# A change to a kernel

A Trainium2 kernel in raw Bass. Each change is traced through the code before it is run; then its result is given, and at the end why.

## The inputs

From the reference program:

~~~python
D_MODEL = 1024
BATCH = 1
SEQ = 256
DEPTH = 1
GRID_W = 64
CTX_LEN = 256
S5_WIDTH = 512
S5_GROUP = 16
S5_GROUPS = S5_WIDTH // S5_GROUP
S5_STATE = 64
SGU_WIDTH = 512
SGU_GROUPS = 8
SGU_GROUP_DIM = SGU_WIDTH // SGU_GROUPS
CHUNK = 128
FFN_HIDDEN = 2816
CONV_K = 3
N_BRANCH = 2
IN_WIDTH = S5_WIDTH + 2 * SGU_WIDTH + N_BRANCH * D_MODEL
N_MOD = 6
EPS = 1e-6
DT_MIN = 1e-3
DT_MAX = 1e-1
kernel_name = 'hybrid_s5_sgu_convffn_block'
~~~

The reference program's inputs, by name, type and shape:

~~~text
x: float32 [1, 256, 1024]
c: float32 [1, 1024]
ctx: float32 [1, 256, 1024]
c_ctx: float32 [1024]
w_ada: float32 [1, 1024, 6144]
b_ada: float32 [1, 6144]
g_mix: float32 [1, 1024]
w_in: float32 [1, 1024, 3584]
s5_a_re: float32 [1, 2, 32, 64]
s5_a_im: float32 [1, 2, 32, 64]
s5_log_step: float32 [1, 2, 32]
s5_b_re: float32 [1, 2, 32, 64, 16]
s5_b_im: float32 [1, 2, 32, 64, 16]
s5_c_re: float32 [1, 2, 32, 16, 64]
s5_c_im: float32 [1, 2, 32, 16, 64]
s5_d: float32 [1, 512]
s5_w_glu: float32 [1, 512, 512]
s5_b_glu: float32 [1, 512]
sgu_ln_g: float32 [1, 512]
sgu_ln_b: float32 [1, 512]
sgu_w: float32 [1, 8, 128, 128]
sgu_b: float32 [1, 8, 128]
w_proj_a: float32 [1, 512, 1024]
w_proj_b: float32 [1, 512, 1024]
b_gate: float32 [1, 2048]
w_out: float32 [1, 1024, 1024]
g_ffn: float32 [1, 1024]
w_up: float32 [1, 1024, 5632]
conv_w: float32 [1, 3, 3, 5632]
conv_b: float32 [1, 5632]
w_down: float32 [1, 2816, 1024]
g_final: float32 [1024]
~~~

## The kernel

This version passes the check below. Parts that the changes do not touch are left out, as marked.

~~~python
from contextlib import ExitStack
import numpy as np
import concourse.bass as bass
from concourse import mybir
F32 = mybir.dt.float32
ALU = mybir.AluOpType
ACT = mybir.ActivationFunctionType
P = 128
D = 1024
KD = D // P
TOK = 256
GRID_W = 64
GRID_H = TOK // GRID_W
S5W = 512
# ... lines 15 to 20 stand in the diff
FFN = 2816
KF = FFN // P
NMOD = 6
EPS = 1e-6
TWO_PI = 2.0 * np.pi
ROUND_MAGIC = 12582912.0
RING = 4
# ... lines 28 to 34 stand in the diff
UNITS = U_OUT + 8
BLK = 8
USLOTS = 11
UP_ROUNDS = KF // USLOTS
# ... lines 39 to 45 stand in the diff
DP = 2 * PAIRS
S5RAW = DP * 2 + DP * H * 4
def build(nc, x_t, ctx_t, pk, s5raw, log_step, early_w, ring_w, up_w, ln, sgu_w, sgu_b, out):
    with ExitStack() as ctx:
        def sb(name, n):
            return ctx.enter_context(nc.sbuf_tensor(name, [P, n], F32))
        def sem(name):
            return ctx.enter_context(nc.semaphore(name))
        bank = [ctx.enter_context(nc.psum_tensor(f"bank{i}", [P, 512], F32)) for i in range(8)]
# ... lines 55 to 58 left out
        ca = ca_region.rearrange("p (r c e h) -> p r c e h", r=2, c=DP, e=T + 1)
# ... lines 60 to 62 left out
        m_toep = m_region.rearrange("p (g m) -> p g m", g=G)
# ... lines 64 to 67 left out
        e_chunk = e_region.rearrange("p (s c) -> p s c", s=2 * CH)
        up_ring = s5_region[:, 0:USLOTS * UNIT].rearrange("p (s n) -> p s n", s=USLOTS)
        x_region = sb("x_region", KD * TOK)
        x_sb = x_region[:, :].rearrange("p (k t) -> p k t", k=KD)
        carry = x_region[:, :].rearrange("p (c s) -> p c s", c=2 * DP)
# ... lines 73 to 79 stand in the diff
        conv = ctx_region[:, 1024:2048].rearrange("p (b n) -> p b n", b=2)
        h_all = sb("h_all", KD * 2 * TOK)[:, :].rearrange("p (k t) -> p k t", k=KD)
        h_x = h_all[:, :, TOK:2 * TOK]
        merged = h_x
# ... lines 84 to 86 left out
        u_x = sb("u_x", 1024)
        y_gelu = u_x[:, :].rearrange("p (m t) -> p m t", m=KS)
        ring_region = sb("ring_region", RING * UNIT)
        ring = ring_region[:, :].rearrange("p (s n) -> p s n", s=RING)
# ... lines 91 to 95 left out
        merge_tmp = sb("merge_tmp", 2 * TOK)[:, :].rearrange("p (b t) -> p b t", b=2)
# ... lines 97 to 99 left out
        squares = z_region[:, 1024:2048].rearrange("p (b n) -> p b n", b=2)
        y_b = z_u
        wide_same, wide_cross = z_region[:, 1024:1536], z_region[:, 1536:2048]
        y_a = z_region[:, 1024:2048].rearrange("p (m t) -> p m t", m=KS)
        entering = merge_tmp.rearrange("p b t -> p (b t)")[:, 0:(BLK - 1) * 2 * DP].rearrange("p (b c) -> p b c", c=2 * DP)
# ... lines 105 to 111 stand in the diff
        scale2 = sb("scale2", KD)
        ones = sb("ones", P)
        ident = sb("ident", P)
        power = sb("power", 2 * (T + 1) * DP)[:, :].rearrange("p (r e c) -> p r e c", r=2, e=T + 1)
        a_raw = sb("a_raw", 3 * DP)
# ... lines 117 to 119 left out
        k_sb = m_region[:, 0:KS * LAGS * H]
        def par(name):
            a, b = _PK[name]
            return pk_sb[:, a:b]
        early = [gate_region[:, k * UNIT:(k + 1) * UNIT] for k in range(2)] + \
# ... lines 125 to 131 stand in the diff
        s_unit = sem("unit_multiplied")
        s_up = [sem(f"up_loaded{i}") for i in range(USLOTS)]
        s_up_used = sem("up_used")
        s_const, s_pad = sem("constants_set"), sem("pad_zeroed")
        s_sq, s_sq_used = sem("squares_ready"), sem("squares_used")
# ... lines 137 to 142 stand in the diff
        s_wsrc, s_tr, s_win = sem("w_src_ready"), sem("transposed"), sem("w_in_evacuated")
        s_ux = sem("u_x_copied")
        s_bpad, s_ca = sem("b_pad_ready"), sem("ca_ready")
        s_u_ps, s_uf, s_u_out, s_uchunk = sem("u_in_psum"), sem("u_feat_ready"), sem("u_stored"), sem("u_chunk_loaded")
        s_z = sem("z_ready")
        s_v_ps, s_v, s_vn = sem("v_in_psum"), sem("v_gelu_ready"), sem("v_normed")
        s_ln = sem("gating_params_loaded")
        s_sgu_ps, s_yb = sem("sgu_in_psum"), sem("y_b_ready")
        s_k_ps, s_k, s_k_out, s_m = sem("k_in_psum"), sem("k_evacuated"), sem("k_stored"), sem("m_loaded")
# ... lines 152 to 158 stand in the diff
        s_xr = sem("x_reloaded")
        s_x1 = sem("x1_ready")
        s_norm2, s_h2 = sem("normed2_ready"), sem("h2_ready")
        s_up_ps, s_upsb, s_conv = sem("up_in_psum"), sem("up_evacuated"), sem("conv_tap")
        s_silu, s_act = sem("silu_ready"), sem("ffn_act_ready")
        s_dn_ps, s_x2, s_fin, s_stored = sem("down_in_psum"), sem("x2_ready"), sem("final_ready"), sem("out_stored")
        s_dve = sem("dve_chain")
        s_pool = sem("pool_chain")
        s_lnvar, s_lnstd = sem("ln_variance_ready"), sem("ln_deviation_ready")
# ... lines 168 to 171 left out
        def ring_ready(pe, u):
            pe.wait_ge(s_ring[u % RING], 16 * (u // RING + 1))
        @block.sync
        def _(sp):
# ... lines 176 to 187 left out
            with sp.Fori(2, full) as i:
                for s in range(RING):
                    sp.wait_ge(s_unit, i * RING + (s - RING + 1))
                    sp.dma_start(ring[:, s, :], ring_w[bass.ds(i * RING + s, 1)].rearrange("a p n -> p (a n)")).then_inc(s_ring[s], 16)
            for u in range(full * RING, UNITS):
                sp.wait_ge(s_unit, u - RING + 1)
                sp.dma_start(ring[:, u % RING, :], ring_w[u]).then_inc(s_ring[u % RING], 16)
            sp.wait_ge(s_y8_ps, 2)
            for s in range(USLOTS):
                sp.dma_start(up_ring[:, s, :], up_w[s]).then_inc(s_up[s], 16)
            with sp.Fori(1, UP_ROUNDS + 1) as r:
                for s in range(USLOTS):
                    sp.wait_ge(s_up_used, r * USLOTS + (s - USLOTS + 1))
                    sp.dma_start(up_ring[:, s, :], up_w[bass.ds(r * USLOTS + s, 1)].rearrange("a p n -> p (a n)")).then_inc(s_up[s], 16)
            for m in range(KD):
                sp.wait_ge(s_fin, m + 1)
                sp.dma_start(out[:, m, :], x_sb[:, m, :]).then_inc(s_stored, 16)
            sp.wait_ge(s_stored, 16 * KD)
# ... lines 206 to 211 stand in the diff
                               pattern=[[-1, P]], channel_multiplier=1).then_inc(s_const, 1)
            pool.memset(b_pad, 0.0).then_inc(s_pad, 1)
            pool.dma_start(sgu_b_sb[0:64, :, :], sgu_b[0:1].partition_broadcast(64)).then_inc(s_ln, 16)
            pool.dma_start(sgu_b_sb[64:128, :, :], sgu_b[1:2].partition_broadcast(64)).then_inc(s_ln, 16)
            pool.wait_ge(s_unit, U_V)
            pool.dma_start(ln_sb, ln.partition_broadcast(P)).then_inc(s_ln, 16)
            pool.dma_start(sgu_w_sb, sgu_w).then_inc(s_ln, 16)
            pool.wait_ge(s_y8_ps, 2)
            pool.dma_start(x_region[:, :], x_t).then_inc(s_xr, 16)
            pool.sem_inc(s_act, 2)
            with pool.Fori(0, KF // 2) as i:
                for b in range(2):
                    pool.wait_ge(s_silu, i * 2 + (b + 1))
                    pool.tensor_tensor(ffn_act[:, bass.ds(i * 2 + b, 1), :].rearrange("p a t -> p (a t)"), silu_sb[:, b, :],
                                       conv[:, b, TOK:2 * TOK], ALU.mult).then_inc(s_act, 1)
        @block.tensor
        def _(pe):
# ... lines 229 to 251 stand in the diff
                    if k == 0 and m % 2 == 0:
                        ring_ready(pe, U_INU + m // 2)
                    mx = pe.matmul(bank[m][:, :], ring[:, U_INU + m // 2, ((m % 2) * KD + k) * P:((m % 2) * KD + k + 1) * P],
# ... lines 255 to 265 stand in the diff
                for r in range(2):
                    pe.wait_ge(s_wsrc, 2 * d + r + 1)
                    for q0 in range(0, PAIRS, 4):
                        if job >= 2:
                            pe.wait_ge(s_win, job - 1)
                        for q in range(4):
                            mx = pe.transpose(bank[4 + job % 2][:, q * P:(q + 1) * P],
                                              w_src[:, d, r, q0 + q].rearrange("p t h -> p (t h)"), ident[:, :])
                        mx.then_inc(s_tr, 1)
                        job += 1
            n_tr = job
            pe.wait_ge(s_mod1, KD)
            for half in range(2):
                u = U_V + half
                ring_ready(pe, u)
                for c in range(2):
                    for kk in range(KD // 2):
                        k = half * (KD // 2) + kk
                        mx = pe.matmul(bank[6 + c][:, :], h_x[:, k, c * P:(c + 1) * P], ring[:, u % RING, kk * 512:(kk + 1) * 512],
# ... lines 285 to 289 left out
            for i in range(2):
                u = U_ZU + i
                ring_ready(pe, u)
                for mm in range(2):
                    for k in range(KD):
                        mx = pe.matmul(bank[4 + i][:, mm * TOK:(mm + 1) * TOK], ring[:, u % RING, (mm * KD + k) * P:(mm * KD + k + 1) * P],
# ... lines 296 to 300 left out
            for q in range(PAIRS):
                m, row = q // 4, 32 * (q % 4)
                base = (m % 2) * LAGS * H
                for d, e0, j0 in ((1, 1, 0), (0, 0, T - 1)):
                    for r in range(2):
                        mx = pe.matmul(bank[6 + m // 2][row:row + 32, base + j0 * H:base + (j0 + T) * H],
# ... lines 307 to 312 left out
            for job in range(8):
# ... lines 314 to 318 left out
                for q in range(q0, q0 + 8):
                    for g2 in range(2):
# ... lines 321 to 323 left out
                        mx = pe.matmul(bank[job % 4][g2 * N:(g2 + 1) * N, (q - q0) * 2 * CH:(q - q0 + 1) * 2 * CH],
                                       w_in_s5[:, d, r, q, g2 * N:(g2 + 1) * N], rhs, start=True, stop=True)
                mx.then_inc(s_e_ps, 1)
# ... lines 327 to 329 left out
            for j in range(4):
                for g2 in range(2):
                    for c in range(2):
                        mx = pe.matmul(bank[6 + j // 2][g2 * 64:(g2 + 1) * 64, (j % 2) * TOK + c * P:(j % 2) * TOK + (c + 1) * P],
                                       v_tok[:, c, (2 * j + g2) * 64:(2 * j + g2 + 1) * 64], sgu_w_sb[:, j, g2 * P:(g2 + 1) * P],
# ... lines 335 to 384 stand in the diff
            pe.wait_ge(s_yb, 4)
            for m in range(KS):
                for k in range(KS):
                    mx = pe.matmul(bank[(2, 6)[m // 2]][:, (m % 2) * TOK:(m % 2 + 1) * TOK],
                                   ring[:, U_GLU % RING, (m * KS + k) * P:(m * KS + k + 1) * P], y_gelu[:, k, :],
                                   start=(k == 0), stop=(k == KS - 1))
# ... lines 391 to 406 stand in the diff
                for half, (u, src) in enumerate(((ub, y_b), (ua, y_a))):
                    if m == 0 and half == 1:
                        pe.wait_ge(s_ya, KS)
                    for k in range(KS):
                        mx = pe.matmul(dst[:, (1 - half) * TOK:(2 - half) * TOK], ring[:, u % RING, ((m % 4) * KS + k) * P:((m % 4) * KS + k + 1) * P],
                                       src[:, k, :], start=(k == 0), stop=(k == KS - 1))
# ... lines 413 to 425 stand in the diff
                    pe.wait_ge(s_mg, KD)
                for mm in range(2):
                    for k in range(KD):
# ... lines 429 to 434 stand in the diff
                          stop=(k == KD - 1)).then_inc(s_sq_used, 1)
            pe.wait_ge(s_h2, KD)
            with pe.Fori(0, UP_ROUNDS) as r:
                for s in range(USLOTS):
                    pe.wait_ge(s_up[s], r * 16 + 16)
                    pe.wait_ge(s_upsb, r * USLOTS + max(1, s - 1))
                    for half in range(2):
                        for k in range(KD):
                            mx = pe.matmul(bank[s % 3][:, half * TOK:(half + 1) * TOK], up_ring[:, s, (half * KD + k) * P:(half * KD + k + 1) * P],
                                           h2[:, k, :], start=(k == 0), stop=(k == KD - 1))
                    mx.then_inc(s_up_used, 1)
            pe.wait_ge(s_h2, KD)
            for k in range(KF):
# ... lines 448 to 451 left out
                for m in range(KD):
                    mx = pe.matmul(bank[4 + m // 2][:, (m % 2) * TOK:(m % 2 + 1) * TOK],
                                   up_ring[:, s, (k % 2) * D + m * P:(k % 2) * D + (m + 1) * P], ffn_act[:, k, :],
                                   start=(k == 0 and m % 2 == 0), stop=(k == KF - 1), skip_group_check=True)
                    if k == KF - 1 and m % 2 == 1:
                        mx.then_inc(s_dn_ps, 1)
            for k in range(KD):
                pe.wait_ge(s_sq, 2 * KD + k + 1)
                pe.matmul(bank[3][:, 0:TOK], ones[:, :], squares[:, k % 2, 0:TOK], start=(k == 0),
                          stop=(k == KD - 1)).then_inc(s_sq_used, 1)
        @block.scalar
        def _(act):
            act.sem_inc(s_gate, 1)
            act.sem_inc(s_upsb, 1)
            act.dma_start(pk_sb[:, :], pk).then_inc(s_pk, 16)
            act.dma_start(a_raw[:, 0:2 * DP], s5raw[:, 0:2 * DP]).then_inc(s_raw, 16)
            for g2 in range(2):
# ... lines 469 to 474 stand in the diff
            act.activation(small[:, 2 * DP:3 * DP], small[:, DP:2 * DP], ACT.Exp).then_inc(s_trig, 1)
            act.wait_ge(s_trig_in, 2)
# ... lines 477 to 499 stand in the diff
                act.wait_ge(s_uf, m + 1)
                act.dma_start(u_dram[m].rearrange("p t c -> p (t c)"), u_feat[:, m, :, :].rearrange("p t c -> p (t c)")).then_inc(s_u_out, 16)
            act.wait_ge(s_ada_ps, KD)
            job = 0
            for d in range(2):
                for r in range(2):
                    for q0 in range(0, PAIRS, 4):
                        act.wait_ge(s_tr, job + 1)
                        act.activation(w_in_s5[:, d, r, q0:q0 + 4, :].rearrange("p q m -> p (q m)"), bank[4 + job % 2][:, :],
                                       ACT.Copy).then_inc(s_win, 1)
                        job += 1
                        if job == 4:
                            act.wait_ge(s_u_out, 16 * KS)
                            for tau in range(T):
                                act.dma_start(u_chunk[tau * H:(tau + 1) * H, :, :],
                                              u_dram[:, :, tau, :].rearrange("m (g h) c -> h (m g) c", h=H)).then_inc(s_uchunk, 16)
# ... lines 516 to 521 left out
            for c in range(2):
                act.wait_ge(s_lnvar, c + 1)
                act.activation(bn[:, 18 + c:19 + c], bn[:, 16 + c:17 + c], ACT.Sqrt).then_inc(s_lnstd, 1)
            for b in range(2):
                act.wait_ge(s_k_ps, b + 1)
                act.activation(k_sb[:, 2 * b * LAGS * H:(2 * b + 2) * LAGS * H], bank[6 + b][:, 0:2 * LAGS * H], ACT.Copy).then_inc(s_k, 1)
            act.wait_ge(s_k, 2)
            act.dma_start(k_dram[:].rearrange("m p n -> p m n"), k_sb[:, :].rearrange("p (m n) -> p m n", m=KS)).then_inc(s_k_out, 16)
            for job in range(8):
# ... lines 531 to 533 left out
                act.activation(e_chunk[:, :, col:col + 8].rearrange("p s c -> p c s"), bank[job % 4][:, :].rearrange("p (c s) -> p c s", c=8),
                               ACT.Copy).then_inc(s_e, 1)
            act.wait_ge(s_k_out, 16)
            for tau in range(T):
                act.dma_start(m_toep[tau * H:(tau + 1) * H, :, :],
                              k_dram[:, :, (T - 1 - tau) * H:(2 * T - 1 - tau) * H].rearrange("m (g h) n -> h (m g) n", h=H)).then_inc(s_m, 16)
            act.wait_ge(s_ux, 1)
# ... lines 541 to 546 stand in the diff
                                       ACT.Sigmoid, bias=par("b_gate")[:, bass.ds(m, 1)]).then_inc(s_gate, 1)
            with act.Fori(0, PART1) as i:
# ... lines 549 to 570 stand in the diff
                    act.wait_ge(s_sq_used, KD + k - 1)
                act.activation(squares[:, k % 2, 0:TOK], x_sb[:, k, :], ACT.Square).then_inc(s_sq, 1)
            act.wait_ge(s_sq_used, 2 * KD)
            act.activation(rstd[:, 0:TOK], bank[6][:, 0:TOK], ACT.Sqrt, scale=1.0 / D, bias=EPS).then_inc(s_std, 1)
            act.wait_ge(s_scale2, 1)
            for k in range(KD):
                act.wait_ge(s_norm2, k + 1)
                act.activation(h2[:, k, :], h2[:, k, :], ACT.Identity, scale=scale2[:, k:k + 1],
                               bias=mod2[:, KD + k:KD + k + 1]).then_inc(s_h2, 1)
            for j in range(KF + 1):
                if j < KF:
# ... lines 582 to 584 left out
                    act.activation(up_sb[:, j % 2, :], bank[(j % USLOTS) % 3][:, :], ACT.Copy).then_inc(s_upsb, 1)
# ... lines 586 to 595 left out
            act.wait_ge(s_sq_used, 3 * KD)
            act.activation(rstd[:, 0:TOK], bank[3][:, 0:TOK], ACT.Sqrt, scale=1.0 / D, bias=EPS).then_inc(s_std, 1)
        @block.vector
        def _(dve):
            count = [0]
            def mark(ins):
                count[0] += 1
                ins.then_inc(s_dve, 1)
            def settle():
                dve.wait_ge(s_dve, count[0])
            def tt(o, a, b, op):
                mark(dve.tensor_tensor(o, a, b, op))
            def ts(o, a, s1, s2, op0, op1=None):
                mark(dve.tensor_scalar(o, a, s1, s2, op0, op1) if op1 is not None else dve.tensor_scalar(o, a, s1, None, op0))
            def col(i):
                return small[:, i * DP:(i + 1) * DP]
# ... lines 612 to 617 stand in the diff
            tt(phase, aim, dt, ALU.mult)
            settle()
            ts(turns, phase, 1.0 / TWO_PI, None, ALU.mult)
            settle()
            ts(t0, turns, ROUND_MAGIC, ROUND_MAGIC, ALU.add, ALU.subtract)
            rest, parts = TWO_PI, []
            for _ in range(3):
                e = np.floor(np.log2(rest))
                part = np.floor(rest / 2.0 ** (e - 7)) * 2.0 ** (e - 7)
# ... lines 627 to 695 left out
            def w_source(d, r):
# ... lines 697 to 703 left out
                dve.tensor_tensor(w_src[:, d, r], w_src[:, d, r], s_big, ALU.add if r else ALU.subtract).then_inc(s_wsrc, 1)
                dve.wait_ge(s_wsrc, 2 * d + r + 1)
            dve.wait_ge(s_pad, 1)
            for g2 in range(2):
                rows = slice(g2 * N, (g2 + 1) * N)
                for r in range(2):
                    ins = dve.tensor_copy(b_pad[rows, r, :, g2, :], b_bar[rows, r])
                    if (g2, r) == (1, 1):
                        ins.then_inc(s_bpad, 1)
# ... lines 713 to 715 left out
            dve.wait_ge(s_std, 1)
            mark(dve.reciprocal(rstd[:, :], rstd[:, :]))
            settle()
# ... lines 719 to 726 stand in the diff
                if k % 2 == 1:
                    w_source(k // 4, (k // 2) % 2)
            dve.wait_ge(s_tr, 16)
            E1 = T + 1
# ... lines 731 to 803 left out
            enter = entering.rearrange("p b (r c) -> p b r c", r=2)
# ... lines 805 to 808 left out
            for b in range(1, BLK - 1):
                tt(n_s, q8, enter[:, b - 1], ALU.mult)
                tt(n_c[:, ::-1, :], cross[:, BLK - 1], enter[:, b - 1], ALU.mult)
                dve.wait_ge(s_dve, count[0] - 1)
# ... lines 813 to 817 left out
            first = 2 * CH // BLK // 2
            carry4 = carry.rearrange("p (r c) s -> p r c s", r=2)
            qj = power[:, 0, 0:NJ, :].rearrange("p j c -> p c j").unsqueeze(1).broadcast_to([P, 2, DP, NJ])
            xj = cross[:, 0:NJ].rearrange("p j r c -> p r c j")
            for b in range(CH // BLK):
                h_in = enter[:, first + b - 1].unsqueeze(3).broadcast_to([P, 2, DP, NJ])
# ... lines 824 to 842 stand in the diff
                    dve.wait_ge(s_z, 2)
                t = merge_tmp[:, j % 2, :]
                tt(t.rearrange("p (c q) -> p c q", c=2), bank[6 + j // 2][:, (j % 2) * TOK:(j % 2 + 1) * TOK].rearrange("p (c q) -> p c q", c=2),
                   sgu_b_sb[:, j, :].unsqueeze(1).broadcast_to([P, 2, P]), ALU.add)
# ... lines 847 to 864 stand in the diff
                tt(t[1], src[:, TOK:2 * TOK], gates[:, KD + m, :], ALU.mult)
                settle()
                dve.tensor_tensor(merged[:, m, :], t[0], t[1], ALU.add).then_inc(s_mg, 1)
                dve.wait_ge(s_mg, m + 1)
            dve.wait_ge(s_xr, 16)
# ... lines 870 to 876 stand in the diff
                    dve.scalar_tensor_tensor(out=scale2[:, :], in0=mod2[:, 2 * KD:3 * KD], scalar=1.0, in1=par("g_ffn"), op0=ALU.add,
                                             op1=ALU.mult).then_inc(s_scale2, 1)
                dve.wait_ge(s_unit, U_OUT + 2 * (m // 2) + 2)
                dve.scalar_tensor_tensor(out=x_sb[:, m, :], in0=bank[OUT_BANK[m // 2]][:, (m % 2) * TOK:(m % 2 + 1) * TOK], scalar=mod2[:, m:m + 1],
                                         in1=x_sb[:, m, :], op0=ALU.mult, op1=ALU.add).then_inc(s_x1, 1)
            dve.wait_ge(s_x1, KD)
            dve.wait_ge(s_std, 2)
            mark(dve.reciprocal(rstd[:, 0:TOK], rstd[:, 0:TOK]))
            settle()
            for k in range(KD):
                dve.tensor_tensor(h2[:, k, :], x_sb[:, k, :], rstd[:, 0:TOK], ALU.mult).then_inc(s_norm2, 1)
            taps = [(dy, dx) for dy in (-1, 0, 1) for dx in (-1, 0, 1) if (dy, dx) != (0, 0)]
            cw = par("conv_w").rearrange("p (m k) -> p m k", k=9)
            with dve.Fori(0, KF // 2) as i:
                for b in range(2):
# ... lines 892 to 895 left out
                    dst = [conv[:, b, half * TOK:(half + 1) * TOK] for half in range(2)]
                    tile = [bass.ds(i * 2 + (b + KF * half), 1) for half in range(2)]
                    for half in range(2):
                        dve.tensor_scalar(dst[half], src[half], cw[:, tile[half], 4], par("conv_b")[:, tile[half]],
                                          ALU.mult, ALU.add).then_inc(s_conv, 1)
# ... lines 901 to 930 left out
def kernel(**inputs):
    import concourse.bacc as bacc
    from concourse.bass_utils import run_bass_kernel_spmd
    a = {k: np.asarray(v) for k, v in inputs.items()}
    w_in, w_ada, w_up = a["w_in"][0], a["w_ada"][0], a["w_up"][0]
    ada1 = _tiles(w_ada[:, :2 * D].reshape(D, 2, KD, P).transpose(0, 2, 1, 3).reshape(D, 2 * D), 2)
    ada = _tiles(w_ada[:, 2 * D:], 2)
# ... lines 938 to 953 stand in the diff
    c_re, c_im = (a[n][0].transpose(0, 1, 3, 2) for n in ("s5_c_re", "s5_c_im"))
    s5raw = np.concatenate([per_state(v) for v in (a["s5_a_re"][0], a["s5_a_im"][0], a["s5_b_re"][0], a["s5_b_im"][0], c_re, c_im)], axis=1)
    log_step = a["s5_log_step"][0].reshape(2, PAIRS, 2).transpose(2, 0, 1).reshape(2, DP)
# ... lines 957 to 972 left out
~~~

## The check

Each version is built for the chip and then run in the instruction-level simulator with its race detector on. The run must end, and the outputs must be finite and agree with the reference within bounds. A version can fail by a data race, a semaphore race, a deadlock, NaN or inf, wrong values, a read of memory that it has not written, or a refusal by the build. The simulator fills memory that was never written with NaN and refuses most reads of bytes that still belong to an earlier tile.

## Change 1, to the kernel above

~~~diff
--- before.py
+++ after.py
@@ -15,6 +15,8 @@
 KS = S5W // P
 G, H, N = 32, 16, 64
 PAIRS = G // 2
+CT = 32
+NCT = P // CT
 T = 8
 CH = TOK // T
 LAGS = 2 * T - 1
@@ -28,7 +30,7 @@
 UNIT = 2048
 U_INU, U_ADA1, U_V, U_ZU, U_LOOP = 0, 2, 4, 6, 8
 LOOPS = 4
-PART1 = 3
+PART1, PART2 = 2, 1
 U_GLU = U_LOOP + 4 * LOOPS
 U_PROJ = U_GLU + 1
 U_OUT = U_PROJ + 8
@@ -39,7 +41,7 @@
 _PK = {}
 _at = 0
 for _name, _w in [("c", KD), ("c_ctx", KD), ("b_ada", NMOD * KD), ("g_mix", KD), ("g_ffn", KD), ("g_final", KD),
-                  ("b_gate", 2 * KD), ("b_glu", KS), ("s5_d", KS), ("conv_b", 2 * KF), ("conv_w", 2 * KF * 9)]:
+                  ("b_gate", 2 * KD), ("b_glu", KS), ("s5_d", KS), ("conv_b", 2 * KF), ("pick", 2), ("conv_w", 2 * KF * 9)]:
     _PK[_name] = (_at, _at + _w)
     _at += _w
 PKW = _at
@@ -73,7 +75,7 @@
         ctx_region = sb("ctx_region", KD * TOK)
         ctx_sb = ctx_region[:, :].rearrange("p (k t) -> p k t", k=KD)
         u_chunk = ctx_region[:, :].rearrange("p (g c) -> p g c", g=G)
-        y_chunk = ctx_region[:, 0:1024]
+        y_tok = ctx_region[:, 0:1024]
         y_feat = ctx_region[:, 1024:2048].rearrange("p (m t c) -> p m t c", m=KS, t=T)
         glu_gate = ctx_region[:, 0:1024].rearrange("p (m t) -> p m t", m=KS)
         up_sb = ctx_region[:, 0:1024].rearrange("p (b n) -> p b n", b=2)
@@ -105,7 +107,10 @@
         sgu_b_sb = sb("sgu_b_sb", 512)[:, :].rearrange("p (j q) -> p j q", j=4)
         rstd = sb("rstd", 512)
         pk_sb = sb("pk_sb", PKW)
-        c_silu = sb("c_silu", 2 * KD)[:, :].rearrange("p (k v) -> p k v", k=KD)
+        c_pad = sb("c_pad", KD * CT)[:, :].rearrange("p (k v) -> p k v", k=KD)
+        c_silu = c_pad[:, :, 0:2]
+        rows1 = merge_tmp
+        rows2 = rstd[:, :].rearrange("p (b t) -> p b t", b=2)
         mod1 = sb("mod1", 4 * KD)[:, :].rearrange("p (k a v) -> p k a v", a=2, v=2)
         scale1 = sb("scale1", 2 * KD)[:, :].rearrange("p (k v) -> p k v", v=2)
         mod2 = sb("mod2", 4 * KD)
@@ -125,7 +130,6 @@
                 [s5_region[:, k * UNIT:(k + 1) * UNIT] for k in range(4)] + [ring[:, 2, :], ring[:, 3, :]]
         u_dram = nc.dram_tensor("u_scratch", [KS, P, T, 2 * CH], F32)
         k_dram = nc.dram_tensor("k_scratch", [KS, P, LAGS * H], F32)
-        y_dram = nc.dram_tensor("y_scratch", [KS, P, T, CH], F32)
         s_pk, s_raw, s_x, s_ctx = sem("pk_loaded"), sem("s5_raw_loaded"), sem("x_loaded"), sem("ctx_loaded")
         s_ls = sem("log_step_loaded")
         s_ring = [sem(f"ring_loaded{i}") for i in range(RING)]
@@ -137,6 +141,9 @@
         s_stat, s_std, s_rstd = sem("stat_summed"), sem("std_ready"), sem("rstd_ready")
         s_csilu = sem("c_silu_ready")
         s_early = [sem(f"early_unit_loaded{k}") for k in range(6)]
+        s_cpad = sem("c_pad_zeroed")
+        s_sqx = sem("squares_of_x_ready")
+        s_rows, s_pick = sem("modulation_rows_ready"), sem("modulation_in_psum")
         s_ada_ps, s_mod1, s_scale1 = sem("ada_in_psum"), sem("mod1_ready"), sem("scale1_ready")
         s_norm, s_h = sem("normed_ready"), sem("h_ready")
         s_trig_in, s_trig = sem("trig_args_ready"), sem("act_exp_sin_done")
@@ -152,7 +159,7 @@
         s_e_ps, s_e, s_scan = sem("e_in_psum"), sem("e_evacuated"), sem("scan_step")
         s_gate = sem("gate_ready")
         s_mod2, s_scale2 = sem("mod2_ready"), sem("scale2_ready")
-        s_y8_ps, s_y8, s_y_out, s_yf = sem("y_chunk_in_psum"), sem("y_chunk_ready"), sem("y_stored"), sem("y_feat_loaded")
+        s_y8_ps, s_y8, s_y_tr = sem("y_by_chunk_in_psum"), sem("y_by_chunk_ready"), sem("y_transposed")
         s_y, s_ygelu = sem("y_with_skip_ready"), sem("y_gelu_ready")
         s_glu_ps, s_glu, s_ya = sem("glu_in_psum"), sem("glu_gate_ready"), sem("y_a_ready")
         s_pr_ps, s_mg = sem("proj_in_psum"), sem("merged_ready")
@@ -206,6 +213,7 @@
         @block.gpsimd
         def _(pool):
             pool.memset(ones[:, :], 1.0).then_inc(s_const, 1)
+            pool.memset(c_pad, 0.0).then_inc(s_cpad, 1)
             pool.memset(ident[:, :], 0.0).then_inc(s_pool, 1)
             pool.wait_ge(s_pool, 1)
             pool.affine_select(out=ident[:, :], in_=ident[:, :], compare_op=ALU.not_equal, fill=1.0, base=0,
@@ -229,23 +237,33 @@
             pe.wait_ge(s_const, 1)
             for k in range(KD):
                 pe.wait_ge(s_sq, k + 1)
+                pe.wait_ge(s_sqx, k + 1)
                 pe.matmul(bank[7][:, :], ones[:, :], squares[:, k % 2, :], start=(k == 0),
                           stop=(k == KD - 1)).then_inc(s_sq_used, 1)
             pe.wait_ge(s_csilu, 1)
-            def first_modulation(k):
+            def modulation_rows(dst, unit, count):
+                u3 = unit.rearrange("p (a k n) -> p k a n", a=2, k=KD)
+                for k in range(KD):
+                    c = k % NCT
+                    mx = pe.matmul(dst[c * CT:(c + 1) * CT, :].rearrange("p (a n) -> p a n", a=2), c_pad[:, k, :], u3[:, k],
+                                   start=(k < NCT), stop=(k >= KD - NCT), skip_group_check=True)
+                mx.then_inc(count, 1)
+            def first_rows(k):
                 if k < 6:
                     pe.wait_ge(s_early[k], 16)
                 else:
                     ring_ready(pe, U_ADA1 + k - 6)
-                if k == 1:
+                if k == 3:
                     pe.wait_ge(s_std, 1)
-                if k >= 2:
-                    pe.wait_ge(s_mod1, k - 1)
+                elif k >= 4:
+                    pe.wait_ge(s_mod1, k - 3)
+                modulation_rows(bank[4 + k % 4][:, 0:2 * P], early[k], s_ada_ps)
+            def first_pick(k):
+                pe.wait_ge(s_rows, k + 1)
                 for a in range(2):
-                    for kk in range(KD):
-                        mx = pe.matmul(bank[6 + k % 2][:, 2 * a:2 * a + 2], early[k][:, (a * KD + kk) * P:(a * KD + kk + 1) * P],
-                                       c_silu[:, kk, :], start=(kk == 0), stop=(kk == KD - 1))
-                mx.then_inc(s_ada_ps, 1)
+                    mx = pe.matmul(bank[4 + k % 4][:, 2 * P + 2 * a:2 * P + 2 * a + 2], rows1[:, k % 2, a * P:(a + 1) * P], par("pick"),
+                                   start=True, stop=True)
+                mx.then_inc(s_pick, 1)
             def u_of_tile(k):
                 pe.wait_ge(s_h, 2 * (k + 1))
                 for m in range(KS):
@@ -255,11 +273,15 @@
                                    h_all[:, k, :], start=(k == 0), stop=(k == KD - 1))
                     if k == KD - 1:
                         mx.then_inc(s_unit, 1)
-            first_modulation(0)
-            for k in range(1, KD):
-                first_modulation(k)
-                u_of_tile(k - 1)
-            u_of_tile(KD - 1)
+            first_rows(0)
+            first_rows(1)
+            first_pick(0)
+            for k in range(KD):
+                if k + 2 < KD:
+                    first_rows(k + 2)
+                if k + 1 < KD:
+                    first_pick(k + 1)
+                u_of_tile(k)
             pe.wait_ge(s_const, 2)
             job = 0
             for d in range(2):
@@ -335,50 +357,64 @@
                                        start=True, stop=True)
                 if j % 2 == 1:
                     mx.then_inc(s_sgu_ps, 1)
+            mod_rows = bank[3][:, 2 * P:4 * P]
             def gates_and_modulation(i):
                 for b in range(2):
-                    for a in range(2):
-                        slot = (U_LOOP + 2 * b + a) % RING
-                        pe.wait_ge(s_ring[slot], (i + (U_LOOP // RING + 1)) * 16)
-                        if a == 0:
-                            pe.wait_ge(s_gate, i * 4 + (2 * b + 1))
-                            for mm in range(2):
-                                for k in range(KD):
-                                    mx = pe.matmul(bank[4 + b][:, mm * TOK:(mm + 1) * TOK], ring[:, slot, (mm * KD + k) * P:(mm * KD + k + 1) * P],
-                                                   h_x[:, k, :], start=(k == 0), stop=(k == KD - 1))
-                        else:
-                            for mm in range(2):
-                                for k in range(KD):
-                                    mx = pe.matmul(bank[3][:, bass.ds(i * 4 + (2 * b + mm), 1)],
-                                                   ring[:, slot, (mm * KD + k) * P:(mm * KD + k + 1) * P],
-                                                   c_silu[:, k, 0:1], start=(k == 0), stop=(k == KD - 1))
-                        mx.then_inc(s_unit, 1)
-            def modulation_unit(u, m0):
+                    slot = (U_LOOP + 2 * b) % RING
+                    pe.wait_ge(s_ring[slot], (i + (U_LOOP // RING + 1)) * 16)
+                    modulation_rows(mod_rows, ring[:, slot, :], s_unit)
+                    slot = (U_LOOP + 2 * b + 1) % RING
+                    pe.wait_ge(s_ring[slot], (i + (U_LOOP // RING + 1)) * 16)
+                    pe.wait_ge(s_gate, i * 4 + (2 * b + 1))
+                    for mm in range(2):
+                        for k in range(KD):
+                            mx = pe.matmul(bank[4 + b][:, mm * TOK:(mm + 1) * TOK], ring[:, slot, (mm * KD + k) * P:(mm * KD + k + 1) * P],
+                                           h_x[:, k, :], start=(k == 0), stop=(k == KD - 1))
+                    mx.then_inc(s_unit, 1)
+                    pe.wait_ge(s_rows, i * 2 + (KD + b + 1))
+                    for mm in range(2):
+                        mx = pe.matmul(bank[3][:, bass.ds(i * 4 + (2 * b + mm), 1)], rows2[:, b, mm * P:(mm + 1) * P], par("pick")[:, 0:1],
+                                       start=True, stop=True)
+                    mx.then_inc(s_pick, 1)
+            def later_rows(u):
                 ring_ready(pe, u)
+                modulation_rows(mod_rows, ring[:, u % RING, :], s_unit)
+            def later_pick(n):
+                pe.wait_ge(s_rows, KD + n + 1)
                 for mm in range(2):
-                    for k in range(KD):
-                        mx = pe.matmul(bank[3][:, m0 + mm:m0 + mm + 1], ring[:, u % RING, (mm * KD + k) * P:(mm * KD + k + 1) * P],
-                                       c_silu[:, k, 0:1], start=(k == 0), stop=(k == KD - 1))
-                mx.then_inc(s_unit, 1)
+                    mx = pe.matmul(bank[3][:, 2 * n + mm:2 * n + mm + 1], rows2[:, n % 2, mm * P:(mm + 1) * P], par("pick")[:, 0:1],
+                                   start=True, stop=True)
+                mx.then_inc(s_pick, 1)
             pe.wait_ge(s_z, 2)
             pe.wait_ge(s_e, 8)
             with pe.Fori(0, PART1) as i:
                 gates_and_modulation(i)
             pe.wait_ge(s_m, 16 * T)
             pe.wait_ge(s_scan, 1)
-            for g2 in range(2):
-                for q in range(PAIRS):
-                    dst = bank[g2][:, q * CH:(q + 1) * CH]
-                    pe.matmul(dst, m_toep[:, 2 * q + g2, :], u_chunk[:, 2 * q + g2, CH:2 * CH], start=True, stop=False)
-                    for d, e0 in ((0, 1), (1, 0)):
-                        for r in range(2):
-                            rhs = carry[g2 * N:(g2 + 1) * N, (r * 2 + d) * PAIRS + q, :]
-                            if d == 1:
-                                rhs = rhs[:, ::-1]
-                            mx = pe.matmul(dst, ca[g2 * N:(g2 + 1) * N, r, d * PAIRS + q, e0:e0 + T, :].rearrange("p e h -> p (e h)"),
-                                           rhs, start=False, stop=(d == 1 and r == 1))
-                mx.then_inc(s_y8_ps, 1)
-            with pe.Fori(PART1, LOOPS) as i:
+            for g8 in range(P // H):
+                g2 = g8 % 2
+                half = slice(g2 * N, (g2 + 1) * N)
+                for part in (None, (0, 0, 1), (0, 1, 1), (1, 0, 0), (1, 1, 0)):
+                    for m in range(KS):
+                        g = m * (P // H) + g8
+                        dst = bank[g8 // 4][m * CH:(m + 1) * CH, (g8 % 4) * P:(g8 % 4 + 1) * P]
+                        if part is None:
+                            pe.matmul(dst, u_chunk[:, g, CH:2 * CH], m_toep[:, g, :], start=True, stop=False, skip_group_check=True)
+                            continue
+                        d, r, e0 = part
+                        lhs = carry[half, (r * 2 + d) * PAIRS + g // 2, :]
+                        mx = pe.matmul(dst, lhs, ca[half, r, d * PAIRS + g // 2, e0:e0 + T, :].rearrange("p e h -> p (e h)"),
+                                       start=False, stop=(d == 1 and r == 1), skip_group_check=True)
+                if g8 % 4 == 3:
+                    mx.then_inc(s_y8_ps, 1)
+            with pe.Fori(PART1, PART1 + PART2) as i:
+                gates_and_modulation(i)
+            pe.wait_ge(s_y8, 2)
+            for tau in range(T):
+                mx = pe.transpose(bank[tau // 4][:, (tau % 4) * P:(tau % 4 + 1) * P], y_tok[:, tau * P:(tau + 1) * P], ident[:, :])
+                if tau % 4 == 3:
+                    mx.then_inc(s_y_tr, 1)
+            with pe.Fori(PART1 + PART2, LOOPS) as i:
                 gates_and_modulation(i)
             ring_ready(pe, U_GLU)
             pe.wait_ge(s_ygelu, 1)
@@ -391,16 +427,19 @@
                 if m == 1:
                     mx.then_inc(s_glu_ps, 1)
             mx.then_inc(s_unit, 1)
+            pe.wait_ge(s_mod2, 1)
             for m in range(KD):
-                ub = U_PROJ + 4 * (m // 4)
-                ua = ub + 1
+                um = U_PROJ + 4 * (m // 4)
+                ub, ua = um + 2, um + 3
+                if m % 2 == 0:
+                    later_rows(um + (m % 4) // 2)
                 dst = bank[PROJ_BANK[m % 4]]
                 if m >= 4:
                     pe.wait_ge(s_mg, m - 3)
                 elif m == 0:
                     pe.wait_ge(s_gate, 4 * LOOPS + 1)
                 elif m == 3:
-                    pe.wait_ge(s_y8, 2)
+                    pe.wait_ge(s_y, 2 * KS)
                 if m % 4 == 0:
                     ring_ready(pe, ub)
                     ring_ready(pe, ua)
@@ -413,13 +452,10 @@
                     if m % 4 == 3 and half == 0:
                         mx.then_inc(s_unit, 1)
                 mx.then_inc(s_unit if m % 4 == 3 else s_pr_ps, 1)
-                if m % 4 == 3:
-                    if m == 3:
-                        pe.wait_ge(s_mod2, 1)
-                    for i in range(2):
-                        modulation_unit(ub + 2 + i, 2 * KD + 4 * (m // 4) + 2 * i)
+                if m % 2 == 1:
+                    later_pick(2 * LOOPS + m // 2)
             for i in range(4):
-                modulation_unit(U_OUT + 2 * i, 3 * KD + 2 * i)
+                later_rows(U_OUT + 2 * i)
                 u = U_OUT + 2 * i + 1
                 ring_ready(pe, u)
                 if i == 0:
@@ -429,6 +465,7 @@
                         mx = pe.matmul(bank[OUT_BANK[i]][:, mm * TOK:(mm + 1) * TOK], ring[:, u % RING, (mm * KD + k) * P:(mm * KD + k + 1) * P],
                                        merged[:, k, :], start=(k == 0), stop=(k == KD - 1))
                 mx.then_inc(s_unit, 1)
+                later_pick(2 * LOOPS + 4 + i)
             for k in range(KD):
                 pe.wait_ge(s_sq, KD + k + 1)
                 pe.matmul(bank[6][:, 0:TOK], ones[:, :], squares[:, k % 2, 0:TOK], start=(k == 0),
@@ -469,6 +506,13 @@
                 act.dma_start(a_raw[g2 * N:(g2 + 1) * N, 2 * DP:3 * DP], log_step[g2:g2 + 1].partition_broadcast(N)).then_inc(s_ls, 16)
             act.dma_start(m_region[:, 2304:2304 + 1024], s5raw[:, 2 * DP:2 * DP + 1024]).then_inc(s_raw, 16)
             act.dma_start(e_region[:, 0:1024], s5raw[:, 2 * DP + 1024:2 * DP + 2048]).then_inc(s_raw, 16)
+            act.wait_ge(s_ctx, 16)
+            for k in range(KD):
+                if k >= 2:
+                    act.wait_ge(s_sq_used, k - 1)
+                act.activation(squares[:, k % 2, 0:TOK], ctx_sb[:, k, :], ACT.Square).then_inc(s_sq, 1)
+            act.wait_ge(s_sq_used, KD)
+            act.activation(rstd[:, :], bank[7][:, :], ACT.Sqrt, scale=1.0 / D, bias=EPS).then_inc(s_std, 1)
             act.wait_ge(s_ls, 32)
             act.activation(small[:, 0:DP], a_raw[:, 2 * DP:3 * DP], ACT.Exp).then_inc(s_trig, 1)
             act.wait_ge(s_trig_in, 1)
@@ -477,23 +521,22 @@
             act.activation(small[:, 5 * DP:6 * DP], small[:, 4 * DP:5 * DP], ACT.Sin).then_inc(s_trig, 1)
             act.activation(small[:, 6 * DP:7 * DP], small[:, 4 * DP:5 * DP], ACT.Sin, scale=0.5).then_inc(s_trig, 1)
             act.wait_ge(s_pk, 16)
+            act.wait_ge(s_cpad, 1)
             act.activation(c_silu.rearrange("p k v -> p v k"), pk_sb[:, 0:2 * KD].rearrange("p (v k) -> p v k", v=2),
                            ACT.Silu).then_inc(s_csilu, 1)
-            act.wait_ge(s_ctx, 16)
-            act.wait_ge(s_x, 16)
-            for k in range(KD):
-                if k >= 2:
-                    act.wait_ge(s_sq_used, k - 1)
-                act.activation(squares[:, k % 2, 0:TOK], ctx_sb[:, k, :], ACT.Square)
-                act.activation(squares[:, k % 2, TOK:2 * TOK], x_sb[:, k, :], ACT.Square).then_inc(s_sq, 1)
-            act.wait_ge(s_sq_used, KD)
-            act.activation(rstd[:, :], bank[7][:, :], ACT.Sqrt, scale=1.0 / D, bias=EPS).then_inc(s_std, 1)
+            def first_rows(k):
+                act.wait_ge(s_ada_ps, k + 1)
+                act.activation(rows1[:, k % 2, :], bank[4 + k % 4][:, 0:2 * P], ACT.Copy).then_inc(s_rows, 1)
+            first_rows(0)
+            first_rows(1)
             for k in range(KD):
                 act.wait_ge(s_scale1, k + 1)
                 for v in (1, 0):
                     act.wait_ge(s_norm, 2 * k + 2 - v)
                     part = h_all[:, k, (1 - v) * TOK:(2 - v) * TOK]
                     act.activation(part, part, ACT.Identity, scale=scale1[:, k, v:v + 1], bias=mod1[:, k, 0, v:v + 1]).then_inc(s_h, 1)
+                if k + 2 < KD:
+                    first_rows(k + 2)
             for m in range(KS):
                 act.wait_ge(s_unit, m + 1)
                 act.activation(u_feat[:, m, :, :], bank[m][:, :].rearrange("p (c t) -> p t c", t=T), ACT.Copy).then_inc(s_uf, 1)
@@ -541,6 +584,8 @@
             def gate_sigmoids(i):
                 for b in range(2):
                     act.wait_ge(s_unit, i * 4 + (U_LOOP + 2 * b + 1))
+                    act.activation(rows2[:, b, :], bank[3][:, 2 * P:4 * P], ACT.Copy).then_inc(s_rows, 1)
+                    act.wait_ge(s_unit, i * 4 + (U_LOOP + 2 * b + 2))
                     for mm in range(2):
                         m = i * 4 + (2 * b + mm)
                         act.activation(gates[:, bass.ds(m, 1), :].rearrange("p a t -> p (a t)"), bank[4 + b][:, mm * TOK:(mm + 1) * TOK],
@@ -549,22 +594,23 @@
                 gate_sigmoids(i)
             act.wait_ge(s_y8_ps, 2)
             for b in range(2):
-                act.activation(y_chunk.rearrange("p (q g c) -> p g q c", g=2, c=CH)[:, b], bank[b][:, :].rearrange("p (q c) -> p q c", c=CH),
-                               ACT.Copy).then_inc(s_y8, 1)
-            act.wait_ge(s_y8, 2)
-            for tau in range(T):
-                act.dma_start(y_dram[:, :, tau, :].rearrange("m (g h) c -> h (m g) c", h=H),
-                              y_chunk[tau * H:(tau + 1) * H, :].rearrange("p (g c) -> p g c", g=G)).then_inc(s_y_out, 16)
-            act.wait_ge(s_y_out, 16 * T)
-            act.dma_start(y_feat.rearrange("p m t c -> p m (t c)"), y_dram[:].rearrange("m p t c -> p m (t c)")).then_inc(s_yf, 16)
-            with act.Fori(PART1, LOOPS) as i:
+                act.activation(y_tok.rearrange("p (t g h) -> p g t h", t=T, h=H)[:, 4 * b:4 * b + 4],
+                               bank[b][:, :].rearrange("p (g t h) -> p g t h", g=4, t=T), ACT.Copy).then_inc(s_y8, 1)
+            with act.Fori(PART1, PART1 + PART2) as i:
                 gate_sigmoids(i)
-            act.wait_ge(s_y, KS)
+            act.wait_ge(s_y, 2 * KS)
             act.activation(y_gelu.rearrange("p m (c t) -> p m t c", t=T), y_feat, ACT.Gelu_apprx_tanh).then_inc(s_ygelu, 1)
+            with act.Fori(PART1 + PART2, LOOPS) as i:
+                gate_sigmoids(i)
             for m in range(KS):
                 act.wait_ge(*((s_unit, U_GLU + 1) if m // 2 else (s_glu_ps, 1)))
                 act.activation(glu_gate[:, m, :], bank[(2, 6)[m // 2]][:, (m % 2) * TOK:(m % 2 + 1) * TOK], ACT.Sigmoid,
                                bias=par("b_glu")[:, m:m + 1]).then_inc(s_glu, 1)
+            for n in range(2 * LOOPS, 2 * LOOPS + 8):
+                m = n - 2 * LOOPS
+                u = U_PROJ + 4 * (m // 2) + m % 2 if m < 4 else U_OUT + 2 * (m - 4)
+                act.wait_ge(s_unit, u + 1)
+                act.activation(rows2[:, n % 2, :], bank[3][:, 2 * P:4 * P], ACT.Copy).then_inc(s_rows, 1)
             for k in range(KD):
                 act.wait_ge(s_x1, k + 1)
                 if k >= 2:
@@ -612,6 +658,11 @@
             are, aim = a_raw[:, 0:DP], a_raw[:, DP:2 * DP]
             dt, re_dt, mag, phase, red, sin, sinh = (col(i) for i in range(7))
             t0, t1, t2, t3, k_re, k_im, den, turns = (col(i) for i in range(7, 15))
+            dve.wait_ge(s_x, 16)
+            for k in range(KD):
+                if k >= 2:
+                    dve.wait_ge(s_sq_used, k - 1)
+                dve.tensor_tensor(squares[:, k % 2, TOK:2 * TOK], x_sb[:, k, :], x_sb[:, k, :], ALU.mult).then_inc(s_sqx, 1)
             dve.wait_ge(s_raw, 48)
             dve.wait_ge(s_trig, 1)
             dve.tensor_tensor(re_dt, are, dt, ALU.mult).then_inc(s_trig_in, 1)
@@ -719,8 +770,8 @@
             for k in range(KD):
                 for src, off in ((ctx_sb, 0), (x_sb, TOK)):
                     dve.tensor_tensor(h_all[:, k, off:off + TOK], src[:, k, :], rstd[:, off:off + TOK], ALU.mult).then_inc(s_norm, 1)
-                dve.wait_ge(s_ada_ps, k + 1)
-                dve.tensor_tensor(mod1[:, k], bank[6 + k % 2][:, 0:4].rearrange("p (a v) -> p a v", v=2),
+                dve.wait_ge(s_pick, k + 1)
+                dve.tensor_tensor(mod1[:, k], bank[4 + k % 4][:, 2 * P:2 * P + 4].rearrange("p (a v) -> p a v", v=2),
                                   par("b_ada")[:, k:k + KD + 1:KD].unsqueeze(2).broadcast_to([P, 2, 2]), ALU.add).then_inc(s_mod1, 1)
                 dve.wait_ge(s_mod1, k + 1)
                 dve.tensor_scalar(scale1[:, k, :], mod1[:, k, 1, :], 1.0, par("g_mix")[:, k:k + 1], ALU.add, ALU.mult).then_inc(s_scale1, 1)
@@ -824,19 +875,23 @@
                 t_sj = wide_same[:, 0:NJ * 2 * DP].rearrange("p (r c j) -> p r c j", r=2, j=NJ)
                 t_cj = wide_cross[:, 0:NJ * 2 * DP].rearrange("p (r c j) -> p r c j", r=2, j=NJ)
                 local = e_chunk[:, (first + b) * BLK:(first + b) * BLK + NJ, :].rearrange("p j (r c) -> p r c j", r=2)
-                dst = carry4[:, :, :, b * BLK + 1:(b + 1) * BLK]
-                mark(dve.tensor_copy(carry4[:, :, :, b * BLK], enter[:, first + b - 1]))
+                by_dir = [(slice(0, PAIRS), carry4[:, :, 0:PAIRS, :]), (slice(PAIRS, DP), carry4[:, :, PAIRS:DP, ::-1])]
+                for cols, c4 in by_dir:
+                    mark(dve.tensor_copy(c4[:, :, :, b * BLK], enter[:, first + b - 1][:, :, cols]))
                 settle()
                 tt(t_sj, qj, h_in, ALU.mult)
                 tt(t_cj[:, ::-1], xj, h_in, ALU.mult)
                 settle()
-                tt(dst, local, t_sj, ALU.add)
-                settle()
-                ins = dve.tensor_tensor(dst, dst, t_cj, ALU.add)
-                if b == CH // BLK - 1:
-                    ins.then_inc(s_scan, 1)
-                else:
-                    mark(ins)
+                for cols, c4 in by_dir:
+                    tt(c4[:, :, :, b * BLK + 1:(b + 1) * BLK], local[:, :, cols], t_sj[:, :, cols], ALU.add)
+                settle()
+                for cols, c4 in by_dir:
+                    dst = c4[:, :, :, b * BLK + 1:(b + 1) * BLK]
+                    ins = dve.tensor_tensor(dst, dst, t_cj[:, :, cols], ALU.add)
+                    if b == CH // BLK - 1 and cols.stop == DP:
+                        ins.then_inc(s_scan, 1)
+                    else:
+                        mark(ins)
             for j in range(4):
                 dve.wait_ge(s_sgu_ps, j // 2 + 1)
                 if j == 0:
@@ -847,18 +902,20 @@
                 settle()
                 dve.tensor_tensor(y_b[:, j, :], z_u[:, j, :], t, ALU.mult).then_inc(s_yb, 1)
             dve.wait_ge(s_yb, 4)
-            dve.wait_ge(s_yf, 16)
-            for m in range(KS):
-                dve.scalar_tensor_tensor(out=y_feat[:, m], in0=u_x[:, m * TOK:(m + 1) * TOK].rearrange("p (t c) -> p t c", t=T), scalar=par("s5_d")[:, m:m + 1], in1=y_feat[:, m],
-                                         op0=ALU.mult, op1=ALU.add).then_inc(s_y, 1)
-            dve.wait_ge(s_unit, U_GLU)
+            for b in range(2):
+                dve.wait_ge(s_y_tr, b + 1)
+                y_ps = bank[b][:, :].rearrange("p (t m c) -> p m t c", t=4, m=KS)
+                for m in range(KS):
+                    dve.scalar_tensor_tensor(out=y_feat[:, m, 4 * b:4 * b + 4], in0=u_x[:, m * TOK:(m + 1) * TOK].rearrange("p (t c) -> p t c", t=T)[:, 4 * b:4 * b + 4],
+                                             scalar=par("s5_d")[:, m:m + 1], in1=y_ps[:, m], op0=ALU.mult, op1=ALU.add).then_inc(s_y, 1)
+            dve.wait_ge(s_pick, KD + 2 * LOOPS)
             dve.tensor_tensor(mod2[:, 0:2 * KD], bank[3][:, 0:2 * KD], par("b_ada")[:, 2 * KD:4 * KD], ALU.add).then_inc(s_mod2, 1)
             for m in range(KS):
                 dve.wait_ge(s_glu, m + 1)
                 dve.tensor_tensor(y_a[:, m, :], y_gelu[:, m, :], glu_gate[:, m, :], ALU.mult).then_inc(s_ya, 1)
             dve.wait_ge(s_gate, 4 * LOOPS + 1)
             for m in range(KD):
-                dve.wait_ge(*((s_unit, U_PROJ + 4 * (m // 4) + 2) if m % 4 == 3 else (s_pr_ps, m - m // 4 + 1)))
+                dve.wait_ge(*((s_unit, U_PROJ + 4 * (m // 4) + 4) if m % 4 == 3 else (s_pr_ps, m - m // 4 + 1)))
                 src = bank[PROJ_BANK[m % 4]]
                 t = merge_tmp[:, 0, :], merge_tmp[:, 1, :]
                 tt(t[0], src[:, 0:TOK], gates[:, m, :], ALU.mult)
@@ -870,7 +927,7 @@
             dve.wait_ge(s_mod2, 1)
             for m in range(KD):
                 if m == KD - 2:
-                    dve.wait_ge(s_unit, U_OUT + 7)
+                    dve.wait_ge(s_pick, KD + 2 * LOOPS + 8)
                     dve.tensor_tensor(mod2[:, 2 * KD:4 * KD], bank[3][:, 2 * KD:4 * KD], par("b_ada")[:, 4 * KD:6 * KD],
                                       ALU.add).then_inc(s_mod2, 1)
                     dve.wait_ge(s_mod2, 2)
@@ -938,16 +995,17 @@
     w_u, w_zu, w_v, w_gate = w_in[:, :512], w_in[:, 512:1024], w_in[:, 1024:1536], w_in[:, 1536:]
     gate = _tiles(w_gate, 2)
     v_units = w_v.reshape(2, 4, P, 512).transpose(0, 2, 1, 3).reshape(2, P, UNIT)
-    loop = np.stack([gate, ada[:8]], axis=1).reshape(4 * LOOPS, P, UNIT)
+    loop = np.stack([ada[:8], gate], axis=1).reshape(4 * LOOPS, P, UNIT)
     pa, pb = _tiles(a["w_proj_a"][0], 4), _tiles(a["w_proj_b"][0], 4)
     last = np.stack([ada[12:16], _tiles(a["w_out"][0], 2)], axis=1).reshape(8, P, UNIT)
     ring_w = np.concatenate([_tiles(w_u, 2), ada1[6:8], v_units, _tiles(w_zu, 2), loop, _tiles(a["s5_w_glu"][0], 4),
-                             pb[0:1], pa[0:1], ada[8:10], pb[1:2], pa[1:2], ada[10:12], last], axis=0)
+                             ada[8:10], pb[0:1], pa[0:1], ada[10:12], pb[1:2], pa[1:2], last], axis=0)
     up = w_up.reshape(KD, P, 2, KF, P).transpose(3, 1, 2, 0, 4).reshape(KF, P, UNIT)
     down = a["w_down"][0].reshape(KF // 2, 2, P, D).transpose(0, 2, 1, 3).reshape(KF // 2, P, UNIT)
     conv_w = a["conv_w"][0].reshape(9, 2 * KF, P).transpose(2, 1, 0).reshape(P, -1)
+    pick = np.tile(np.eye(CT, 2, dtype=np.float32), (NCT, 1))
     pk = np.concatenate(_features(a["c"][0], a["c_ctx"], a["b_ada"][0], a["g_mix"][0], a["g_ffn"][0], a["g_final"], a["b_gate"][0],
-                                  a["s5_b_glu"][0], a["s5_d"][0], a["conv_b"][0]) + [conv_w], axis=1)
+                                  a["s5_b_glu"][0], a["s5_d"][0], a["conv_b"][0]) + [pick, conv_w], axis=1)
     def per_state(v):
         v = v.reshape(2, PAIRS, 2, N, -1)
         return v.transpose(2, 3, 0, 1, 4).reshape(P, -1)
~~~

### Trace

1. Hunks in order.
- Constants: CT=32, NCT=4; PART1 goes 3→2, PART2=1; "pick" (2 columns) joins `_PK`.
- `y_chunk` becomes `y_tok` (ctx_region 0:1024).
- `c_silu` becomes a slice of `c_pad` [P,8,32]. `rows1` aliases merge_tmp and `rows2` aliases rstd.
- y_dram is removed. New semaphores: s_cpad, s_sqx, s_rows, s_pick, s_y_tr.
- Pool zeroes c_pad.
- PE: modulation by rows and pick in banks 4–7 and bank 3; y in [chunk, time·feature] form in banks 0–1, then 8 transposes; projection units are reordered.
- ACT: ctx squares and std move earlier, row copies are added, y copies replace the DRAM round trip, gate loops split 2+1+1.
- DVE: x squares, mod1 from the pick, carry stored reversed for d=1, skip added out of PSUM.
- Host: loop, projection and pick packing.

2. Statistics. ACT writes `squares[:, k % 2, 0:TOK]` and DVE writes `TOK:2*TOK`; both wait `s_sq_used, k - 1` for k≥2. At k=2 the count 1 means matmul 0 is done, so slot 0 is free; k=7 waits 6, matmul 5, slot 1. PE waits both s_sq and s_sqx at k+1. DVE reads x under `dve.wait_ge(s_x, 16)`, ACT reads ctx under s_ctx. Could moving std ahead of the Exp chain block? DVE's squares come before its s_trig wait and need only PE, whose only earlier wait shown is s_const. No cycle.

3. c_pad. The Pool memset increments s_cpad; ACT waits it, writes Silu and increments s_csilu; PE waits that. s_pk precedes, so `par("pick")` is loaded before any pick.

4. Row arithmetic. `c = k % NCT` sends k=0..7 to output partitions 32c, with start for k<4 and stop for k≥4. Does one start clear another's partial? The Trainium skill's PSUM page says a first_mm clears the bank only over the 32-partition quadrants written; each c is its own quadrant, so k=4 adds to k=0. Operands: weights [128,32], moving [128,2,128] out of `(a k n)`, output [32,2,128]. All 128 rows get written, those beyond v=0,1 as zero. The pick is eye(32,2) tiled four times, so the matmul sums the four quadrants and selects v. Output [128,2] at column 256+2a matches the DVE view `(a v)`. Values agree.

5. Banks 4–7 in the first part. first_rows(3) uses bank 7 and waits s_std 1, after the statistics read. first_rows(4) waits s_mod1 1, so bank 4 has been read; first_rows(7) waits 4. ACT reads after s_ada_ps, PE picks in the same bank only after s_rows k+1, DVE reads after s_pick k+1: no two engines meet there. The w_in transposes reuse banks 4 and 5 without a wait for jobs 0–1. Is mod1 finished? u_of_tile(7) waits s_h 16, which ACT gives after s_scale1 8, which follows every mod1 read.

6. Order for k. PE: rows0, rows1, pick0, rows2, pick1, u0, rows3, pick2, u1. ACT: copies 0 and 1, h(0), copy 2, h(1), copy 3. h(0) needs scale1(0), from pick0; pick2 needs copy 2, which follows h(0). All advance. Does ACT overwrite rows1 slot 0 at copy 2 while pick0 reads? ACT has s_scale1≥1, which follows s_pick 1. At the end, copy 7 follows scale1(5), hence pick 5.

7. rows1 is merge_tmp, also `entering`, written in the scan; DVE has by then waited s_pick 8. Whether left-out earlier lines touch merge_tmp cannot be seen. rows2 is rstd: the last norm read precedes ACT's h work, so the loop copies follow. The second Sqrt into rstd waits s_sq_used 2·KD, from PE matmuls issued after the last pick; matmuls complete in program order.

8. Gate loops. Units are 8+4i+{0,1,2,3} = mod, gate, mod, gate; the host stack `[ada[:8], gate]` agrees. For i=0,b=0: rows raise s_unit to 9, ACT waits 0+8+0+1=9, copies, s_rows 9; the gate unit makes 10 and ACT waits 10; the pick waits `i * 2 + (KD + b + 1)`=9. For i=3,b=1: ACT waits 23 and 24, the pick waits 16. Rows use bank 3 columns 256:512, picks columns 0–15. The next rows come after the pick, which waited on the ACT copy, so ACT and PE never share bank 3. The e evacuations of bank 3 close by `pe.wait_ge(s_e, 8)`.

9. Later modulation. U_PROJ+0,1 are ada, +2,+3 are pb, pa, and the host order matches. s_unit: m=0 gives U_PROJ+1, m=2 gives +2, m=3 gives +3 and +4; DVE waits +4 at m=3. ACT's u list is U_PROJ+0,1,4,5, then U_OUT+0,2,4,6, matching later_rows. All four units of a group sit in the ring together; loading um+3 waits s_unit um, already met. Picks: 8+8+8=24, DVE waits `KD + 2 * LOOPS + 8`=24. The first mod2 read waits 16 and PE holds at s_mod2 1 before touching bank 3 again. ACT reaches the row copies after glu_gate, which needs GLU only; pick 8 comes after m=0 and 1, whose s_ya comes through DVE. No cycle.

10. Carry. d=1 is stored through `carry4[:, :, PAIRS:DP, ::-1]`: b=0 writes columns 31 and 30..24, b=3 writes 7 and 6..0, which equals the removed read reversal. Operands have three free dims, as qj's broadcast form already has. The final d=0 add is marked only on s_dve, and s_scan comes from the d=1 add. Can PE read d=0 too early? The Trainium skill states VectorE's queue is strict FIFO; the d=1 add is issued after, as the b_pad copies do with one increment on the last. It rests on in-order completion, a small risk.

11. y matmuls. Output `[m*32:(m+1)*32, (g8%4)*128:...]`: weights u_chunk [128,32] or carry [64,32], moving m_toep or ca [.,128]; this is the old product transposed, with g=8m+g8, g2=g8%2 and q=g//2. Per quadrant m the five parts finish before g8+1 starts in that bank, so first_mm clears nothing live. Row halves switch between even and odd g8, with four full-row matmuls between. The last matmuls of g8=3 and 7 give s_y8_ps 2.

12. y_tok overlies u_chunk; ACT waits s_y8_ps 2. Its row is (t g h), partition (m c). Transpose tau lands as [(g h),(m c)] at (tau%4)·128, after s_y8 2. DVE views `(t m c)` with t=4 and writes y_feat from u_x and the bank: one PSUM input and one SBUF input, legal.

13. Loop order: PE i=0,1, y, i=2, transposes, i=3, GLU; ACT i=0,1, y copies, i=2, Gelu, i=3. Gelu needs DVE, which needs transposes already issued before i=3. The early reload of x_region and up_ring at s_y8_ps 2 hits nothing the transposes read.

14. Space grows by 960 bytes of c_pad plus 8; the total cannot be formed from printed lines.

15. Weighing: no fault found. The riskiest new access is PE's read of the d=0 carry under s_scan, closed by FIFO order on the Vector queue with `ins.then_inc(s_scan, 1)` on the last add. Hidden PROJ_BANK/OUT_BANK and merge_tmp uses leave some doubt. The forecast is a pass.

Verdict before the run: it passes the check (chance of passing: 84 in 100).

### Result

The version failed with a data race.

~~~text
PsumBankConflict: PSUM bank conflict (core 0): PE WRITE(bank0) and the earlier PE WRITE(bank0) both use PSUM bank 0, partitions 0-31, and nothing orders them: the earlier instruction is PE instruction #561 and engine PE is only synchronized with PE instructions through #526. PSUM collision: two Tensor Engine matmuls from different row tiles (stationary operands at SBUF partitions 0 and 64, tiling mode 64x32) write the same PSUM bank quadrant (partitions 0-31 and 0-31) without ordering. The PE array runs different row tiles of one tiling mode concurrently; on trn2 this is NRT error 1004 (PSUM_COLLISION) at 4 or more fp32 columns per matmul and silently wrong sums at 1-2 columns.
Prior Instruction I-959 :  PE Matmult out=[dt.float32@bank0_set:[[512, 32], [1, 128]]] in=[dt.float32@s5_region_set+15104:[[25600, 64], [1, 128]], dt.float32@x_region_set+1536:[[2048, 64], [1, 32]]] start_tensor_calc=False stop_tensor_calc=True tile_size=(64, 32) tile_position=(0, 0) 
Current Instruction I-967 :  PE Matmult out=[dt.float32@bank0_set+128:[[512, 32], [1, 128]]] in=[dt.float32@s5_region_set+1646608:[[25600, 64], [1, 128]], dt.float32@x_region_set+131072:[[2048, 64], [1, 32]]] start_tensor_calc=False stop_tensor_calc=False tile_size=(64, 32) tile_position=(64, 0) 
~~~

## Trying a fix

Two PE matmuls of mode 64x32 meet in bank 0, partitions 0-31. The prior, I-959, has its stationary carry at partition 0 and offset 1536, so g8=0, m=0, d=1, r=1. The current, I-967, reads from partition 64 and writes bank0+128: g8=1, m=0, d=0, r=0. PE instruction #561 is the earlier one; PE is synchronized only through #526. The line `dst = bank[g8 // 4]...` set this off: it puts even and odd g8 in one bank, while the removed code used `bank[g2]`. The four full-row matmuls that step 11 places between them are no wait. Every change of g8 inside a bank repeats this. A repair must give each row tile its own bank, which needs no waits. The increment and the ACT copies must follow that layout.

~~~diff
--- before.py
+++ after.py
@@ -398,5 +398,5 @@
                     for m in range(KS):
                         g = m * (P // H) + g8
-                        dst = bank[g8 // 4][m * CH:(m + 1) * CH, (g8 % 4) * P:(g8 % 4 + 1) * P]
+                        dst = bank[g2][m * CH:(m + 1) * CH, (g8 // 2) * P:(g8 // 2 + 1) * P]
                         if part is None:
                             pe.matmul(dst, u_chunk[:, g, CH:2 * CH], m_toep[:, g, :], start=True, stop=False, skip_group_check=True)
@@ -406,5 +406,5 @@
                         mx = pe.matmul(dst, lhs, ca[half, r, d * PAIRS + g // 2, e0:e0 + T, :].rearrange("p e h -> p (e h)"),
                                        start=False, stop=(d == 1 and r == 1), skip_group_check=True)
-                if g8 % 4 == 3:
+                if g8 >= P // H - 2:
                     mx.then_inc(s_y8_ps, 1)
             with pe.Fori(PART1, PART1 + PART2) as i:
@@ -595,5 +595,5 @@
             act.wait_ge(s_y8_ps, 2)
             for b in range(2):
-                act.activation(y_tok.rearrange("p (t g h) -> p g t h", t=T, h=H)[:, 4 * b:4 * b + 4],
+                act.activation(y_tok.rearrange("p (t g b h) -> p b g t h", t=T, b=2, h=H)[:, b],
                                bank[b][:, :].rearrange("p (g t h) -> p g t h", g=4, t=T), ACT.Copy).then_inc(s_y8, 1)
             with act.Fori(PART1, PART1 + PART2) as i:
~~~

Bank 0 now takes only row tile 0 and full-row matmuls, bank 1 only row tile 64 and full-row ones, the mixture the passing kernel had. Column block j of bank b holds g8=2j+b, and the split `(t g b h)` stores it back at that place, so the transposes see the same y_tok. The increments fall after g8=6 and 7, and s_y8_ps still reaches 2. What remains is a second fault in the untested later code, chiefly the projection and modulation tail. Chance of passing: 84 in 100.

The patched version passed the check.

The run confirms separate banks by row half, the moved increment and the ACT view; nothing was run on a chip. It tests the three edits only together. The patch cures the fault and keeps the change, and it adds no wait. "A repair must give each row tile its own bank" is too strong: the message objects to writes "without ordering", so a completion wait is another way.

## Why change 1 failed

The deciding rule is in the Trainium skill's PSUM page: different row tiles may not access one PSUM bank at the same time, and software has to keep them apart. Before the change `for g2 in range(2)` stood outermost with `dst = bank[g2]...`, so each bank saw one 64-row half. For a chip, message and page give error 1004 at this width of 128 fp32 columns; no run here shows whether the full-row matmuls between the pair would separate it there, so the harm is unclear.

The trace in hindsight. Step 11 went wrong. It wrote "Row halves switch between even and odd g8, with four full-row matmuls between" and took that as keeping the two row tiles apart. It tested only whether a start cleared a live sum, and never listed which row tiles write each bank quadrant. The pairing of `bank[g8 // 4]` with `g2 = g8 % 2` was there to be read, and so were the removed lines that had kept the halves in separate banks.

Step 15 then ranked step 10's read of the d=0 carry as the riskiest access, which it was not: the patched version leaves the scan as it was and passes. Step 11's other finding, that the five parts finish before the next start in their bank and quadrant, holds, and the patched version keeps that order.

To carry over. When matmuls that use different row tiles of one tiling mode (here, 64-row operands starting at partitions 0 and 64) are reordered or rebanked, list for each PSUM bank and quadrant which of these row tiles write it; issue order on TensorE does not settle two of them, so look for separate banks, a wait or an explicit drain.
